# A change to a kernel

A Trainium2 kernel in Tile for eight cores. Each change is traced through the code before it is run; then its result is given, and at the end why.

## The inputs

From the reference program:

~~~python
D_MODEL = 2048
BATCH = 1
SEQ = 256
DEPTH = 1
HEAD_DIM = 128
MIX_WIDTH = D_MODEL
GDN_WIDTH = MIX_WIDTH // 2
MOBA_WIDTH = MIX_WIDTH - GDN_WIDTH
GDN_HEADS = GDN_WIDTH // HEAD_DIM
MOBA_HEADS = MOBA_WIDTH // HEAD_DIM
CONV_WIDTH = 4
GDN_CHUNK = 64
MOBA_BLOCK = 256
MOBA_TOPK = 3
MOBA_QCHUNK = 16
MEM_LEN = 256
MEM_HEADS = 4
MEM_WIDTH = MEM_HEADS * HEAD_DIM
D_FF = 4 * D_MODEL
NORM_EPS = 1e-6
IN_SPLITS = (GDN_WIDTH, GDN_WIDTH, GDN_WIDTH, GDN_WIDTH, GDN_HEADS, GDN_HEADS,
             MOBA_WIDTH, MOBA_WIDTH, MOBA_WIDTH)
IN_WIDTH = sum(IN_SPLITS)
kernel_name = 'hybrid_gdn_moba_block'
F32 = jnp.float32
_drawn_inputs = setup_float32
def setup_float32(seed: int = 0) -> dict:
    key = jax.random.key(0)
    ks = jax.random.split(key, 24)
    nrm = lambda kk, shape, fan_in: jax.random.normal(kk, shape, F32) * fan_in ** -0.5
    gain = lambda kk, n: 1.0 + 0.02 * jax.random.normal(kk, (DEPTH, n), F32)
    dt = jnp.exp(jax.random.uniform(ks[5], (DEPTH, GDN_HEADS), F32, np.log(1e-3), np.log(1e-1)))
    return {
        'x': jax.random.normal(ks[0], (BATCH, SEQ, D_MODEL), F32),
        'mem': jax.random.normal(ks[1], (BATCH, MEM_LEN, D_MODEL), F32),
        'pre_mix_norm': gain(ks[2], D_MODEL),
        'w_in': nrm(ks[3], (DEPTH, D_MODEL, IN_WIDTH), D_MODEL),
        'conv_w': nrm(ks[4], (DEPTH, CONV_WIDTH, 3 * GDN_WIDTH), CONV_WIDTH),
        'a_log': jnp.log(jax.random.uniform(ks[6], (DEPTH, GDN_HEADS), F32, 1.0, 16.0)),
        'dt_bias': dt + jnp.log(-jnp.expm1(-dt)),
        'gdn_norm_w': gain(ks[7], HEAD_DIM),
        'w_out': nrm(ks[8], (DEPTH, MIX_WIDTH, D_MODEL), MIX_WIDTH),
        'post_mix_norm': gain(ks[9], D_MODEL),
        'pre_mem_norm': gain(ks[10], D_MODEL),
        'mem_kv_norm': gain(ks[11], D_MODEL),
        'w_mq': nrm(ks[12], (DEPTH, D_MODEL, MEM_WIDTH), D_MODEL),
        'w_mk': nrm(ks[13], (DEPTH, D_MODEL, MEM_WIDTH), D_MODEL),
        'w_mv': nrm(ks[14], (DEPTH, D_MODEL, MEM_WIDTH), D_MODEL),
        'w_mo': nrm(ks[15], (DEPTH, MEM_WIDTH, D_MODEL), MEM_WIDTH),
        'post_mem_norm': gain(ks[16], D_MODEL),
        'pre_mlp_norm': gain(ks[17], D_MODEL),
        'w_up': nrm(ks[18], (DEPTH, D_MODEL, D_FF), D_MODEL),
        'w_down': nrm(ks[19], (DEPTH, D_FF, D_MODEL), D_FF),
        'post_mlp_norm': gain(ks[20], D_MODEL),
    }
def setup_float32(seed=0):
    import zlib
    import numpy as np
    out = dict(_drawn_inputs(seed))
    spreads = {}
    factors = {'gdn_norm_w': 4.431,
     'post_mix_norm': 3.825,
     'pre_mem_norm': 4.91,
     'mem_kv_norm': 3.389,
     'post_mem_norm': 45.393,
     'pre_mlp_norm': 51.857,
     'post_mlp_norm': 86.044}
    for name, (base, spread) in spreads.items():
        noise = np.random.default_rng([zlib.crc32(name.encode()), seed]).standard_normal(out[name].shape)
        drawn = base * np.exp(spread * noise) if base else spread * noise
        out[name] = __import__('jax').numpy.asarray(drawn.astype(out[name].dtype))
    for name, factor in factors.items():
        out[name] = (out[name] * factor).astype(out[name].dtype)
    return out
def setup_inputs():
    return {k: jnp.asarray(v).astype(jnp.bfloat16) for k, v in setup_float32(0).items()}
~~~

## The kernel

This version passes the check below. Parts that the changes do not touch are left out, as marked.

~~~python
import ml_dtypes
import numpy as np
import concourse.bass as bass
from concourse import mybir
F32 = mybir.dt.float32
BF = mybir.dt.bfloat16
HF = mybir.dt.float16
ACT = mybir.ActivationFunctionType
ALU = mybir.AluOpType
AX = mybir.AxisListType
S8 = ("core_a", "core_b", "hbm")
EPS = 1e-6
NEG = -1e30
D = 2048
T = 256
# ... lines 16 to 21 left out
        "w_down": (None, S8, None),
    }
# ... lines 24 to 39 stand in the diff
    strict = c > s
    bf["m_s8"] = neg(strict & (c // 8 == s // 8))
    for b in (8, 16, 32, 64):
        bf["m_c%d" % b] = neg((c // (2 * b) == s // (2 * b)) & (c // b == s // b + 1))
    bf["m_st8"] = neg(strict & (c // 8 == s // 8)).T
    bf["m_it"] = neg(c >= s).T
    q = 128 + c
    key = np.arange(256)[None, :]
    bf["negd"] = np.where(key <= q, -(q - key).astype(np.float32), NEG).astype(np.float32)
    return bf, f, hf
def _pack(d, dt):
    off, parts, n = {}, [], 0
    for k, v in d.items():
        off[k] = (n, v.shape[1])
        parts.append(v)
        n += v.shape[1]
    return off, np.ascontiguousarray(np.concatenate(parts, axis=1).astype(dt)), n
# ... lines 57 to 62 stand in the diff
    hoff, harr, hn = _pack(hfd, np.float16)
    foff, farr, fn = _pack(ffd, np.float32)
# ... lines 65 to 76 stand in the diff
        tc.sbuf_pool(name="tm", bufs=6) as tmp,
        tc.psum_pool(name="ps", bufs=8) as psp,
        nc.allow_non_contiguous_dma(reason="small loads"),
    ):
        def ps(shape=(128, 512), dt=F32):
            return psp.tile(list(shape), dt, tag="ps", name="pst")
        def sb(shape, dt, name, **kw):
            return pool.tile(list(shape), dt, name=name, tag=kw.pop("tag", name), **kw)
        SC.preload_act_table_set("natural_log_exp_and_others")
        epst = sb([128, 1], F32, "epst")
        PL.memset(epst[:], EPS)
        def rsq(dst, src, scale=1.0):
            SC.activation(dst, src, ACT.Ln, bias=epst[:, 0:1], scale=scale)
            SC.activation(dst, dst, ACT.Exp, scale=-0.5)
        def sigm(dst, src, nscale):
            SC.activation(dst, src, ACT.Exp, scale=nscale)
            SC.activation(dst, dst, ACT.Ln, bias=1.0)
            SC.activation(dst, dst, ACT.Exp, scale=-1.0)
        def tf(nm):
            return tmp.tile([128, 256], F32, name=nm, tag="f1k")
        pid = SP.partition_id()
        pida = SC.partition_id()
        paced = []
        def wload(out, in_, depth=3):
            i = SP.dma_start(out=out, in_=in_)
            if len(paced) >= depth:
                tc.add_manual_dep(i.ins, paced[-depth].ins.name, mybir.DependencyInfo(
                    mybir.DependencyClass.Sync, mybir.DependencyReason.DATA), reason="pace")
            paced.append(i)
            return i
        x_sb = sb([128, 2, D], BF, "x_sb", tag="xm")
        xv = ins["x"][0].rearrange("(j p) d -> p j d", p=128)
        wrow = sb([16, 128], BF, "wrow")
        crow = sb([12, 128], BF, "crow")
        cbh = sb([128, bn + hn], BF, "cbh")
# ... lines 112 to 164 stand in the diff
            wload(wmq[:, 4 * i:4 * i + 4], ins["w_mq"][0].rearrange("(k p) c -> p k c", p=128)[:, 4 * i:4 * i + 4])
# ... lines 166 to 171 stand in the diff
        wdnt = sb([128, 8, D], BF, "wdnt", tag="big1")
# ... lines 173 to 190 stand in the diff
        r2 = r1[:].bitcast(BF)
        o_all = h3_all[:]
        cc_ctx = tc.collective(
            replica_groups=[list(range(8))],
            shared_outs=[kv_all[:], r1[:], h3_all[:]],
            sems=sem_n,
# ... lines 197 to 209 stand in the diff
        junk2 = sb([128, 512], BF, "junk2")
        for qd in range(4):
            pt = ps([128, 4, T], BF)
            for k4 in range(4):
                kt = 4 * qd + k4
                for j in range(2):
                    PE.transpose(pt[:, k4, 128 * j:128 * j + 128], x_sb[:, j, 128 * kt:128 * kt + 128], ident)
            if qd % 2 == 0:
                DVE.tensor_tensor(
                    xT[:, 4 * qd:4 * qd + 4, :], pt[:], wcol[:, 4 * qd:4 * qd + 4].unsqueeze(2).broadcast_to([128, 4, T]), ALU.mult)
# ... lines 220 to 383 stand in the diff
                    DVE.tensor_copy(dst, src)
                else:
# ... lines 386 to 407 stand in the diff
            PE.matmul(p[:, 0:128], P2[:, 1], P2[:, 0], start=True, stop=True)
            PE.matmul(p[:, 128:256], P2[:, 0], P2[:, 1], start=True, stop=True)
            PE.matmul(p[:, 256:512], identh, X0[:].rearrange("p a b -> p (a b)"), start=True, stop=False)
            PE.matmul(p[:, 256:384], P2[:, 0], X0[:, 0], start=False, stop=False)
            PE.matmul(p[:, 384:512], P2[:, 1], X0[:, 1], start=False, stop=True)
# ... lines 413 to 418 stand in the diff
            p = ps()
            PE.matmul(p[:, 0:256], identh, P4[:, 2:4].rearrange("p a b -> p (a b)"), start=True, stop=False)
            PE.matmul(p[:, 0:128], P4[:, 0], P4[:, 2], start=False, stop=False)
            PE.matmul(p[:, 128:256], P4[:, 1], P4[:, 3], start=False, stop=True)
# ... lines 423 to 429 stand in the diff
                PE.matmul(p[:, 0:128], Cs[j][:, lv], Ds[j][:, 0], start=True, stop=True)
# ... lines 431 to 436 stand in the diff
                n = 256 if lv < 3 else 128
                PE.matmul(p[:, 0:n], identh, Ds[j][:].rearrange("p a b -> p (a b)")[:, 0:n], start=True, stop=False)
# ... lines 439 to 441 left out
                Dt = sb([128, 2, 128], HF, "D%d_%d" % (lv + 1, j), tag="D%d_%d" % (lv % 2, j))
                evac(j, Dt[:].rearrange("p a b -> p (a b)")[:, 0:n], p[:, 0:n])
# ... lines 444 to 461 stand in the diff
        DVE.tensor_copy(vn0[:], pu[:, 0:128])
        pwT = ps()
# ... lines 464 to 560 stand in the diff
        mrs = sb([128, 1], F32, "mrs")
        DVE.tensor_reduce(mrs[:], msq[:], AX.X, ALU.add)
        rsq(mrs[:], mrs[:], 1.0 / D)
        mdg = sb([128, 128], HF, "mdg")
        DVE.tensor_scalar(mdg[:], identh, mrs[:, 0:1], None, ALU.mult)
        memT = sb([128, 16, 128], HF, "memT", tag="mT")
        mem_v = mem_sb.rearrange("p (f k) -> p k f", k=16)
        for q4 in range(4):
# ... lines 569 to 571 left out
            DVE.tensor_tensor(
                memT[:, 4 * q4:4 * q4 + 4], pt[:].rearrange("p (a b) -> p a b", b=128),
                kvw[:, 4 * q4:4 * q4 + 4].unsqueeze(2).broadcast_to([128, 4, 128]), ALU.mult)
        pkv = ps()
        for kt in range(16):
            PE.matmul(pkv[:, 0:128], wmk[:, kt, :], memT[:, kt, :], start=(kt == 0), stop=(kt == 15))
        for kt in range(16):
# ... lines 579 to 581 left out
        inc = cc.remote_dma_broadcast_einops(kv_all[:], kv[:], remote_sem=sems[0], repeat="R p c -> S p R c")
        cc.wait_inc(sems[0], inc, acquire=[kv_all[:]])
        def own_sum(r):
            p = ps()
            for h in range(2):
                for ch in range(4):
                    PE.matmul(p[32 * ch:32 * ch + 32, :], CH("sel%d" % h), r[:, h, 512 * ch:512 * ch + 512],
                              start=(h == 0), stop=(h == 1), tile_position=(0, 32 * ch))
            return p
        cnt = [0]
        def row_rstd(src, scale=1.0):
# ... lines 593 to 595 left out
            SC.activation(junk[:], src, ACT.Square, scale=D ** -0.5, accum_out=ss[:])
            p = ps()
            PE.matmul(p[:, 0:1], CF("chsum"), ss[:], start=True, stop=True)
            r = sb([128, 1], F32, "rr%d" % i)
            rsq(r[:], p[:, 0:1], scale)
# ... lines 601 to 607 stand in the diff
            return o
        def scaled(src, w, nm, dt):
            h = sb([128, 512], dt, nm, tag={"h2": "C0", "h3": "P4_0"}[nm])
            DVE.tensor_tensor(h[:], src, nw[w][:], ALU.mult)
            return h
        def transp4(h, nm, dt, idn):
# ... lines 614 to 616 left out
            t = sb([128, 512], dt, nm, tag={"h2T": "C1", "h3T": "P4_1"}[nm])
            DVE.tensor_copy(t[:], p[:])
            return t
        x1 = add_norm(own_sum(r1)[:], nw["post_mix_norm"][:], xo[:], "x1")
        h2 = scaled(x1[:], "pre_mem_norm", "h2", HF)
        h2T = transp4(h2, "h2T", HF, identh)
        rq = row_rstd(x1[:])
        pq = ps()
# ... lines 625 to 661 left out
        x2 = add_norm(pca[:], nw["post_mem_norm"][:], x1[:], "x2")
        h3 = scaled(x2[:], "pre_mlp_norm", "h3", BF)
        h3T = transp4(h3, "h3T", BF, ident)
        inc = cc.remote_dma_broadcast_einops(h3_all[:], h3T[:], remote_sem=sems[3], repeat="R p c -> S p R c")
# ... lines 666 to 671 left out
        DVE.tensor_scalar(wfin[:], nw["post_mlp_norm"][:], r3s[:, 0:1], None, ALU.mult)
# ... lines 673 to 685 left out
        for h in range(2):
            for ch in range(4):
# ... lines 688 to 690 left out
                dst = fp[:, h, 512 * ch:512 * ch + 512]
# ... lines 692 to 695 left out
            inc = cc.remote_dma_broadcast_einops(r2[:, h, :], fp[:, h, :], remote_sem=sems[4 + h], rearrange="R (S a) c -> S (R a) c")
            cc.wait_inc(sems[4 + h], inc, acquire=[r2[:, h, :]])
        x3 = add_norm(own_sum(r2)[:], wfin[:], x2[:], "x3", BF, r3s[:, 1:2])
        inc = cc.remote_dma_broadcast_einops(o_all, x3[:], remote_sem=sems[6], repeat="R p c -> S p R c")
# ... lines 700 to 702 left out
        for ch in range(4):
# ... lines 704 to 706 left out
~~~

## The check

Each version is built for the chip and then run in the instruction-level simulator with its race detector on. The run must end, and the outputs must be finite and agree with the reference within bounds. A version can fail by a data race, a semaphore race, a deadlock, NaN or inf, wrong values, a read of memory that it has not written, or a refusal by the build. The simulator fills memory that was never written with NaN and refuses most reads of bytes that still belong to an earlier tile. Tile gives a tile its slot at its first write; tiles of one tag take their slots in the order in which the code first writes them, while other ready work may be reordered; a deadlock over slots is found when the kernel is built.

## Change 1, to the kernel above

~~~diff
--- before.py
+++ after.py
@@ -24,16 +24,10 @@
 def _consts():
     i = np.arange(128)
     c, s = i[:, None], i[None, :]
-    bf = {}
-    bf["ident"] = (c == s).astype(np.float32)
-    hf = {"identh": bf["ident"]}
+    bf, hf, f = {}, {}, {}
     for h in range(2):
         m = np.arange(32)[None, :]
         hf["sel%d" % h] = ((c % 16) == (m - 16 * h)).astype(np.float32)
-    hf["ones"] = np.ones((128, 128), np.float32)
-    f = {}
-    f["identf"] = (c == s).astype(np.float32)
-    f["tri"] = (c <= s).astype(np.float32)
     f["chsum"] = ((c % 32) == (s % 32)).astype(np.float32)
     def neg(mask):
         return np.where(mask, 0.0, NEG).astype(np.float32)
@@ -57,6 +51,7 @@
 def kernel(tc, ins, outs):
     nc = tc.nc
     PE, DVE, SC, PL, SP = nc.tensor, nc.vector, nc.scalar, nc.gpsimd, nc.sync
+    ET = mybir.EngineType
     out = outs[0]
     bfd, ffd, hfd = _consts()
     boff, barr, bn = _pack(bfd, ml_dtypes.bfloat16)
@@ -65,12 +60,8 @@
     cb_d = nc.inline_tensor(np.ascontiguousarray(np.concatenate([barr, harr.view(ml_dtypes.bfloat16)], axis=1)), name="cb_tab")
     cf_d = nc.inline_tensor(farr, name="cf_tab")
     slopes = np.exp2(-8.0 * np.arange(1, 9) / 8).astype(np.float32).reshape(8, 1)
-    sl_d = nc.inline_tensor(slopes, name="sl_tab")
-    oh = np.zeros((8, 16, 2), np.float32)
-    for r in range(8):
-        oh[r, r, 0] = 1.0
-        oh[r, 8 + r, 1] = 1.0
-    oh_d = nc.inline_tensor(oh, name="oh_tab")
+    hd_tab = np.concatenate([np.eye(8, dtype=np.float32), slopes], axis=1)
+    hd_d = nc.inline_tensor(np.ascontiguousarray(hd_tab), name="hd_tab")
     sem_n = 8
     with (
         tc.sbuf_pool(name="sb", bufs=1) as pool,
@@ -112,53 +103,58 @@
         cb = cbh[:, 0:bn]
         chf = cbh[:, bn:bn + hn].bitcast(HF)
         w16 = sb([128, 16, 16], BF, "w16")
+        hsc = sb([128, 2], BF, "hsc")
+        hdr = sb([128, 9], F32, "hdr")
         wi = ins["w_in"][0].rearrange("(k p) c -> p k c", p=128)
-        SC.dma_start(out=wrow[0:16, :], in_=ins["pre_mix_norm"][0].rearrange("(k p) -> k p", p=128))
-        SC.dma_start(out=cbh[:], in_=cb_d[:])
+        win = sb([128, 7, 16, 128], BF, "win", tag="big1")
+        order = [("k", 1024), ("v", 2048), ("q", 0), ("mk", 5136), ("mq", 4112), ("z", 3072), ("mv", 6160)]
+        W = {nm: win[:, gi] for gi, (nm, off) in enumerate(order)}
+        offs = dict(order)
+        def load_w(nm):
+            SP.dma_start(out=W[nm], in_=wi[:, :, bass.ds(pid * 128 + offs[nm], 128)])
+        SC.dma_start(out=wrow[:], in_=ins["pre_mix_norm"][0].rearrange("(k p) -> k p", p=128))
         SC.dma_start(out=crow[:], in_=ins["conv_w"][0].rearrange("t (g c) -> g t c", g=3)[:, :, bass.ds(pida * 128, 128)])
         for qd in range(4):
             SP.dma_start(out=x_sb[:, :, 512 * qd:512 * (qd + 1)], in_=xv[:, :, 512 * qd:512 * (qd + 1)])
         SP.dma_start(out=w16[:], in_=wi[:, :, 4096:4112])
-        win = sb([128, 7, 16, 128], BF, "win", tag="big1")
-        order = [("k", 1024), ("v", 2048), ("q", 0), ("mk", 5136), ("mq", 4112), ("mv", 6160), ("z", 3072)]
-        W = {}
-        selab = sb([16, 2], F32, "selab")
-        hsc = sb([128, 2], BF, "hsc")
-        slope = sb([128, 1], F32, "slope")
-        gnw = sb([128, 128], BF, "gnw")
+        load_w("k")
+        SC.dma_start(out=hdr[:], in_=hd_d[bass.ds(pida, 1), :].broadcast_to([128, 9]))
+        SC.dma_start(out=hsc[:, 0:1], in_=ins["a_log"][0:1, bass.ds(pida, 1)].broadcast_to([128, 1]))
+        SC.dma_start(out=hsc[:, 1:2], in_=ins["dt_bias"][0:1, bass.ds(pida, 1)].broadcast_to([128, 1]))
+        SP.dma_start(out=cbh[:], in_=cb_d[:])
+        load_w("v")
+        load_w("q")
+        load_w("mk")
+        gnw = sb([128, 1], BF, "gnw")
+        SP.dma_start(out=gnw[:], in_=ins["gdn_norm_w"][0].rearrange("(p o) -> p o", o=1))
+        load_w("mq")
+        load_w("z")
+        wout = sb([128, 2, D], BF, "wout")
+        wload(wout[:, 0], ins["w_out"][0][bass.ds(pid * 128, 128), :])
+        load_w("mv")
+        wload(wout[:, 1], ins["w_out"][0][bass.ds(pid * 128 + 1024, 128), :])
         cf = sb([128, fn], F32, "cf")
-        for gi, (nm, off) in enumerate(order):
-            SP.dma_start(out=win[:, gi], in_=wi[:, :, bass.ds(pid * 128 + off, 128)])
-            W[nm] = win[:, gi]
-            if gi == 0:
-                SP.dma_start(out=cf[:], in_=cf_d[:])
-                SP.dma_start(out=selab[:], in_=oh_d[bass.ds(pid, 1)].rearrange("o a b -> (o a) b"))
-                SP.dma_start(out=hsc[:, 0:1], in_=ins["a_log"][0:1, bass.ds(pid, 1)].broadcast_to([128, 1]))
-                SP.dma_start(out=hsc[:, 1:2], in_=ins["dt_bias"][0:1, bass.ds(pid, 1)].broadcast_to([128, 1]))
-            if gi == 2:
-                SP.dma_start(out=slope[:], in_=sl_d[bass.ds(pid, 1), :].broadcast_to([128, 1]))
-                SP.dma_start(out=gnw[:], in_=ins["gdn_norm_w"][0:1, :].broadcast_to([128, 128]))
-        wout = sb([128, 2, D], BF, "wout")
-        for i in range(2):
-            wload(wout[:, i], ins["w_out"][0][bass.ds(pid * 128 + 1024 * i, 128), :])
+        SP.dma_start(out=cf[:], in_=cf_d[:])
+        xo = sb([128, 512], BF, "xo")
+        nw = {}
+        xr = ins["x"][0].rearrange("(h t) d -> h t d", h=2)
+        def load_norm(nm):
+            t = sb([128, 512], BF, nm)
+            SP.dma_start(out=t[:], in_=ins[nm][0:1, :].rearrange("o (c f) -> c o f", f=512).broadcast_to([4, 32, 512]))
+            nw[nm] = t
         memw = sb([128, 2, D], BF, "memw", tag="xm")
         mem_sb = memw[:, 0]
         wload(mem_sb, ins["mem"][0])
+        kvw = sb([128, 16], BF, "kvw")
+        SP.dma_start(out=kvw[:], in_=ins["mem_kv_norm"][0].rearrange("(p k) -> p k", k=16))
         wmk = memw[:, 1].rearrange("p (k c) -> p k c", c=128)
         wload(wmk, ins["w_mk"][0].rearrange("(p k) c -> p k c", k=16))
         wmv = sb([128, 16, 128], BF, "wmv")
         wload(wmv[:], ins["w_mv"][0].rearrange("(p k) c -> p k c", k=16))
-        kvw = sb([128, 16], BF, "kvw")
-        SP.dma_start(out=kvw[:], in_=ins["mem_kv_norm"][0].rearrange("(p k) -> p k", k=16))
-        xo = sb([128, 512], BF, "xo")
-        nw = {}
-        xr = ins["x"][0].rearrange("(h t) d -> h t d", h=2)
         for ch in range(4):
             SP.dma_start(out=xo[32 * ch:32 * ch + 32, :], in_=xr[:, bass.ds(pid * 16, 16), 512 * ch:512 * ch + 512])
-        for nm in ("post_mix_norm", "pre_mem_norm", "post_mem_norm", "pre_mlp_norm", "post_mlp_norm"):
-            t = sb([128, 512], BF, nm)
-            SP.dma_start(out=t[:], in_=ins[nm][0:1, :].rearrange("o (c f) -> c o f", f=512).broadcast_to([4, 32, 512]))
-            nw[nm] = t
+        load_norm("post_mix_norm")
+        load_norm("pre_mem_norm")
         wmem = sb([128, 2, 4 * D], BF, "wmem")
         wmq = wmem[:, 0].rearrange("p (k c) -> p k c", c=512)
         for i in range(4):
@@ -166,6 +162,8 @@
         wmo = wmem[:, 1].rearrange("p (k c) -> p k c", c=D)
         for i in range(4):
             wload(wmo[:, i], ins["w_mo"][0][128 * i:128 * i + 128, :])
+        load_norm("post_mem_norm")
+        load_norm("pre_mlp_norm")
         wup = sb([128, 16, 1024], BF, "wup")
         for i in range(8):
             wload(wup[:, 2 * i:2 * i + 2], ins["w_up"][0].rearrange("(k p) c -> p k c", p=128)[:, 2 * i:2 * i + 2])
@@ -173,18 +171,16 @@
         wdn = [wdnt[:, i] for i in range(8)]
         for i in range(8):
             wload(wdn[i], ins["w_down"][0][128 * i:128 * i + 128, :])
+        load_norm("post_mlp_norm")
         def CB(nm):
             o, n = boff[nm]
             return cb[:, o:o + n]
-        def CF(nm, m=1):
+        def CF(nm):
             o, n = foff[nm]
-            return cf[:, o:o + n * m]
+            return cf[:, o:o + n]
         def CH(nm):
             o, n = hoff[nm]
             return chf[:, o:o + n]
-        ident = CB("ident")
-        identh = CH("identh")
-        identf = CF("identf")
         kv_all = sb([128, 8, 256], HF, "kv_all")
         r1 = sb([128, 2, D], HF, "r1")
         h3_all = sb([128, 8, 512], BF, "h3_all")
@@ -197,13 +193,40 @@
         )
         cc = cc_ctx.__enter__()
         sems = list(cc.sems)
+        ms = tc.manual_schedule(engines={ET.PE, ET.DVE, ET.Activation, ET.Pool})
+        ms.__enter__()
+        idt = sb([128, 128], BF, "ident")
+        PL.memset(idt[:], 0.0)
+        PL.affine_select(out=idt[:], in_=idt[:], pattern=[[-1, 128]], compare_op=ALU.not_equal, fill=1.0, base=0, channel_multiplier=1)
+        ident = idt[:]
+        idth = sb([128, 128], HF, "identh")
+        PL.tensor_copy(idth[:], ident)
+        identh = idth[:]
+        onef = sb([128, 128], F32, "onef")
+        PL.memset(onef[:], 1.0)
+        onesh = sb([128, 128], HF, "onesh")
+        PL.memset(onesh[:], 1.0)
+        trif = sb([128, 128], F32, "trif")
+        PL.affine_select(out=trif[:], in_=onef[:], pattern=[[1, 128]], compare_op=ALU.is_ge, fill=0.0, base=0, channel_multiplier=-1)
+        idtf = sb([128, 128], F32, "identf")
+        PL.tensor_copy(idtf[:], ident)
+        identf = idtf[:]
+        raws = {}
+        for nm in ("k", "v", "q"):
+            raws[nm] = sb([128, 3 + T], HF, "raw_" + nm)
+            PL.memset(raws[nm][:, 0:3], 0.0)
         wcol = sb([128, 28], F32, "wcol")
         pw = ps([128, 1024], BF)
-        PE.transpose(pw[:, 0:16], wrow[0:16, :], ident[0:16, 0:16])
+        PE.transpose(pw[:, 0:16], wrow[:], ident[0:16, 0:16])
         DVE.tensor_copy(wcol[:, 0:16], pw[:, 0:16])
-        pw2 = ps([128, 1024], BF)
-        PE.transpose(pw2[:, 0:12], crow[:], ident[0:12, 0:12])
-        DVE.tensor_copy(wcol[:, 16:28], pw2[:, 0:12])
+        PE.transpose(pw[:, 16:28], crow[:], ident[0:12, 0:12])
+        DVE.tensor_copy(wcol[:, 16:28], pw[:, 16:28])
+        diag = {}
+        for gi, nm in ((1, "k"), (2, "v"), (0, "q")):
+            dg = sb([128, 4, 128], HF, "diag_" + nm)
+            for tap in range(4):
+                PL.tensor_scalar(dg[:, tap], identh, wcol[:, 16 + 4 * gi + tap:17 + 4 * gi + tap], None, ALU.mult)
+            diag[nm] = dg
         xT = sb([128, 16, T], HF, "xT", tag="send")
         ssx = sb([128, 2, 4], F32, "ssx")
         junk = sb([128, 512], BF, "junk")
@@ -220,164 +243,216 @@
             else:
                 for k4 in range(4):
                     SC.activation(xT[:, 4 * qd + k4, :], pt[:, k4, :], ACT.Copy, scale=wcol[:, 4 * qd + k4:4 * qd + k4 + 1])
-        for qd in range(4):
             SC.activation(junk[:], x_sb[:, 0, 512 * qd:512 * qd + 512], ACT.Square, accum_out=ssx[:, 0, qd:qd + 1])
             xs = x_sb[:, 1, 512 * qd:512 * qd + 512]
             DVE.scalar_tensor_tensor(junk2[:], xs, 1.0, xs, ALU.mult, ALU.mult, accum_out=ssx[:, 1, qd:qd + 1])
         rstd = sb([128, 2], F32, "rstd")
         DVE.tensor_reduce(rstd[:], ssx[:], AX.X, ALU.add)
         rsq(rstd[:], rstd[:], 1.0 / D)
-        prb = ps([128, 512])
-        rsb = tf("rsb")[:].rearrange("p (a b) -> p a b", b=128)
-        for j in range(2):
-            DVE.tensor_copy(rsb[:, j], rstd[:, j:j + 1].broadcast_to([128, 128]))
-            PE.matmul(prb[:, 128 * j:128 * j + 128], rsb[:, j], identf, start=True, stop=True)
-        rbc = sb([128, T], F32, "rbc")
-        DVE.tensor_copy(rbc[:], prb[:, 0:T])
+        def mm_proj(p, nm, k0, k1):
+            for kt in range(k0, k1):
+                PE.matmul(p[:, 0:T], W[nm][:, kt, :], xT[:, kt, :], start=(kt == 0), stop=(kt == 15))
         pg = ps()
-        for kt in range(16):
-            PE.matmul(pg[0:16, 0:T], w16[:, kt, :], xT[:, kt, :], start=(kt == 0), stop=(kt == 15))
-        gr = tf("gr")[0:16, :]
-        DVE.tensor_tensor(gr, pg[0:16, 0:T], rbc[0:16, :], ALU.mult)
-        selb = sb([16, 128], F32, "selb")
-        DVE.tensor_copy(selb[:], selab[:, 1:2].broadcast_to([16, 128]))
-        pb = ps()
-        PE.matmul(pb[:, 0:T], selb[:], gr, start=True, stop=True)
-        for j in range(2):
-            PE.matmul(pb[:, T + 2 * j:T + 2 * j + 2], gr[:, 128 * j:128 * j + 128], selab[:], start=True, stop=True)
+        for j in range(2):
+            for kt in range(16):
+                PE.matmul(pg[:, 16 * j:16 * j + 16], xT[:, kt, 128 * j:128 * j + 128], w16[:, kt, :], start=(kt == 0), stop=(kt == 15))
+        pk = ps()
+        mm_proj(pk, "k", 0, 8)
         dtb = sb([128, 1], F32, "dtb")
         DVE.tensor_copy(dtb[:], hsc[:, 1:2])
         nexpa = sb([128, 1], F32, "nexpa")
         SC.activation(nexpa[:], hsc[:, 0:1], ACT.Exp)
+        rdg = tf("rdg")
+        prb = ps()
+        for j in range(2):
+            DVE.tensor_scalar(rdg[:, 128 * j:128 * j + 128], identf, rstd[:, j:j + 1], None, ALU.mult)
+        PE.matmul(prb[:, 0:T], onef[:], rdg[:], start=True, stop=True)
+        mm_proj(pk, "k", 8, 16)
+        rbc = sb([128, T], F32, "rbc")
+        SC.activation(rbc[:], prb[:, 0:T], ACT.Copy)
+        gs = sb([128, 2, 2, 8], F32, "gs")
+        for j in range(2):
+            DVE.scalar_tensor_tensor(gs[:, j], pg[:, 16 * j:16 * j + 16].rearrange("p (a b) -> p a b", b=8), rstd[:, j:j + 1],
+                                     hdr[:, 0:8].unsqueeze(1).broadcast_to([128, 2, 8]), ALU.mult, ALU.mult)
         ab = sb([128, 2, 2], F32, "ab")
-        DVE.tensor_copy(ab[:].rearrange("p a b -> p (a b)"), pb[:, T:T + 4])
-        u = sb([128, 2], F32, "u")
-        DVE.tensor_scalar(u[:], ab[:, :, 0], dtb[:, 0:1], None, ALU.add)
-        ua = sb([128, 2], F32, "ua")
-        DVE.scalar_tensor_tensor(ua[:], u[:], -1.0, u[:], ALU.mult, ALU.max)
-        ue = sb([128, 2], F32, "ue")
+        DVE.tensor_reduce(ab[:], gs[:], AX.X, ALU.add)
+        DVE.tensor_scalar(ab[:, :, 0], ab[:, :, 0], dtb[:, 0:1], None, ALU.add)
+        DVE.tensor_scalar(ab[:, :, 1], ab[:, :, 1], -1.0, None, ALU.mult)
+        ua = sb([128, 2, 2], F32, "ua")
+        DVE.scalar_tensor_tensor(ua[:], ab[:], -1.0, ab[:], ALU.mult, ALU.max)
+        ue = sb([128, 2, 2], F32, "ue")
         SC.activation(ue[:], ua[:], ACT.Exp, scale=-1.0)
-        ul = sb([128, 2], F32, "ul")
-        SC.activation(ul[:], ue[:], ACT.Ln, bias=1.0)
+        SC.activation(ue[:], ue[:], ACT.Ln, bias=1.0)
+        DVE.tensor_tensor(raws["k"][:, 3:3 + T], pk[:, 0:T], rbc[:], ALU.mult)
+        def conv_T(nm):
+            p = ps()
+            for tap in range(4):
+                PE.matmul(p[:, 0:T], diag[nm][:, tap], raws[nm][:, tap:tap + T], start=(tap == 0), stop=(tap == 3))
+            return p
+        pck = conv_T("k")
+        sp = sb([128, 2, 2], F32, "sp")
+        DVE.scalar_tensor_tensor(sp[:], ab[:], 0.0, ue[:], ALU.max, ALU.add)
         g = sb([128, 2], F32, "g")
-        DVE.scalar_tensor_tensor(g[:], u[:], 0.0, ul[:], ALU.max, ALU.add)
-        DVE.tensor_scalar(g[:], g[:], nexpa[:, 0:1], -1.0, ALU.mult, ALU.mult)
-        beta_bc = sb([128, T], F32, "beta_bc")
-        sigm(beta_bc[:], pb[:, 0:T], -1.0)
-        beta = sb([128, 2], F32, "beta")
-        sigm(beta[:], ab[:, :, 1], -1.0)
-        gb = tf("gb")[:].rearrange("p (a b) -> p a b", b=128)
+        DVE.tensor_scalar(g[:], sp[:, :, 0], nexpa[:, 0:1], -1.0, ALU.mult, ALU.mult)
+        lnb = sb([128, 2], F32, "lnb")
+        DVE.tensor_scalar(lnb[:], sp[:, :, 1], -1.0, None, ALU.mult)
+        R = sb([128, 2, 2, 128], F32, "Rg", tag="da0")
+        for j in range(2):
+            DVE.tensor_scalar(R[:, j, 1], trif[:], g[:, j:j + 1], None, ALU.mult)
+            DVE.scalar_tensor_tensor(R[:, j, 0], identf, lnb[:, j:j + 1], R[:, j, 1], ALU.mult, ALU.add)
+        thk = tf("thk")
+        sigm(thk[:], pck[:, 0:T], -1.0)
         pG = ps()
+        PE.matmul(pG[:], onef[:], R[:].rearrange("p a b c -> p (a b c)"), start=True, stop=True)
         pc = ps()
-        for j in range(2):
-            DVE.tensor_copy(gb[:, j], g[:, j:j + 1].broadcast_to([128, 128]))
-            PE.matmul(pG[:, 128 * j:128 * j + 128], gb[:, j], CF("tri"), start=True, stop=True)
-            PE.matmul(pc[:, j:j + 1], CF("tri"), g[:, j:j + 1], start=True, stop=True)
-        Gb = sb([128, 2, 128], F32, "Gb")
-        DVE.tensor_copy(Gb[:].rearrange("p a b -> p (a b)"), pG[:, 0:T])
+        PE.matmul(pc[:, 0:2], trif[:], g[:], start=True, stop=True)
+        pv = ps()
+        mm_proj(pv, "v", 0, 8)
+        s_k = tf("s_k")
+        DVE.tensor_tensor(s_k[:], pck[:, 0:T], thk[:], ALU.mult)
         Gc = sb([128, 2], F32, "Gc")
         DVE.tensor_copy(Gc[:], pc[:, 0:2])
-        eG = sb([128, 2], F32, "eG")
-        SC.activation(eG[:], Gc[:], ACT.Exp)
-        eTail = sb([128, 2], F32, "eTail")
-        for j in range(2):
-            SC.activation(eTail[:, j:j + 1], Gc[:, j:j + 1], ACT.Exp, scale=-1.0, bias=Gb[:, j, 127:128])
+        Gp = sb([128, 2], F32, "Gp")
+        DVE.tensor_tensor(Gp[:], Gc[:], lnb[:], ALU.add)
+        sqk = sb([128, T], BF, "sq_k")
+        SC.activation(sqk[:], s_k[:], ACT.Square)
         eGb = sb([128, 128], F32, "eGb")
-        SC.activation(eGb[:], Gb[:, 1], ACT.Exp)
+        SC.activation(eGb[:], pG[:, 384:512], ACT.Exp)
+        kbs = sb([128, 2], F32, "kbs")
+        SC.activation(kbs[:], Gp[:], ACT.Exp)
+        beta = sb([128, 2], F32, "beta")
+        SC.activation(beta[:], lnb[:], ACT.Exp)
+        def l2rows(sq):
+            p = ps()
+            PE.matmul(p[:, 0:T], onesh[:], sq[:], start=True, stop=True)
+            return p
+        pnk = l2rows(sqk)
+        mm_proj(pv, "v", 8, 16)
         dec = []
-        for j in range(2):
-            da = sb([128, 7, 128], F32, "da%d" % j)
-            o0 = boff["m_s8"][0]
+        o0, o1 = boff["m_s8"][0], boff["m_st8"][0]
+        for j in range(2):
+            da = sb([128, 7, 128], F32, "dc%d" % j, tag="da%d" % (1 + j))
             DVE.scalar_tensor_tensor(
-                da[:, 0:5], Gb[:, j].unsqueeze(1).broadcast_to([128, 5, 128]), Gc[:, j:j + 1],
+                da[:, 0:5], pG[:, 256 * j + 128:256 * j + 256].unsqueeze(1).broadcast_to([128, 5, 128]), Gp[:, j:j + 1],
                 cb[:, o0:o0 + 640].rearrange("p (a b) -> p a b", b=128), ALU.subtract, ALU.subtract, reverse1=True)
-            o1 = boff["m_st8"][0]
             DVE.scalar_tensor_tensor(
-                da[:, 5:7], Gb[:, j].unsqueeze(1).broadcast_to([128, 2, 128]), Gc[:, j:j + 1],
+                da[:, 5:7], pG[:, 256 * j:256 * j + 256].rearrange("p (a b) -> p a b", b=128), Gc[:, j:j + 1],
                 cb[:, o1:o1 + 256].rearrange("p (a b) -> p a b", b=128), ALU.subtract, ALU.add)
-            SC.activation(da[:], da[:], ACT.Exp)
             dec.append(da)
-        diag = {}
-        for gi, nm in enumerate(("q", "k", "v")):
-            dg = sb([128, 4, 128], HF, "diag_" + nm)
+        rnk = tf("rnk")
+        rsq(rnk[:], pnk[:, 0:T])
+        for j in range(2):
+            SC.activation(dec[j][:], dec[j][:], ACT.Exp)
+        kh = sb([128, T], HF, "h_k")
+        DVE.tensor_tensor(kh[:], s_k[:], rnk[:], ALU.mult)
+        DVE.tensor_tensor(raws["v"][:, 3:3 + T], pv[:, 0:T], rbc[:], ALU.mult)
+        pgr, ptk = ps(), ps([128, 2, 128], HF)
+        for j in range(2):
+            cs = slice(128 * j, 128 * j + 128)
+            PE.matmul(pgr[:, cs], kh[:, cs], kh[:, cs], start=True, stop=True)
+        for j in range(2):
+            PE.transpose(ptk[:, j], kh[:, 128 * j:128 * j + 128], identh)
+        pcv = ps()
+        for j in range(2):
             for tap in range(4):
-                PL.tensor_scalar(dg[:, tap], identh, wcol[:, 16 + 4 * gi + tap:17 + 4 * gi + tap], None, ALU.mult)
-            diag[nm] = dg
-        def proj_T(nm):
-            p = ps()
-            for kt in range(16):
-                PE.matmul(p[:, 0:T], W[nm][:, kt, :], xT[:, kt, :], start=(kt == 0), stop=(kt == 15))
-            return p
-        def raw(nm):
-            p = proj_T(nm)
-            r = sb([128, 3 + T], HF, "raw_" + nm)
-            PL.memset(r[:, 0:3], 0.0)
-            DVE.tensor_tensor(r[:, 3:3 + T], p[:, 0:T], rbc[:], ALU.mult)
-            return r
-        def silu_T(nm):
-            r = raw(nm)
-            p = ps()
-            for tap in range(4):
-                PE.matmul(p[:, 0:T], diag[nm][:, tap], r[:, tap:tap + T], start=(tap == 0), stop=(tap == 3))
-            th = tf("th_" + nm)
-            sigm(th[:], p[:, 0:T], -1.0)
-            s = tf("s_" + nm)
-            DVE.tensor_tensor(s[:], p[:, 0:T], th[:], ALU.mult)
-            return s
-        def norm_T(s, nm, scale):
-            sq = sb([128, T], HF, "sq_" + nm)
-            SC.activation(sq[:], s[:], ACT.Square)
-            p = ps()
-            PE.matmul(p[:, 0:T], CH("ones"), sq[:], start=True, stop=True)
-            rn = tf("rn_" + nm)
-            rsq(rn[:], p[:, 0:T])
-            h = sb([128, T], HF, "h_" + nm)
-            DVE.scalar_tensor_tensor(h[:], s[:], scale, rn[:], ALU.mult, ALU.mult)
-            return h
-        s_k = silu_T("k")
-        kh = norm_T(s_k, "k", 1.0)
-        kb = sb([128, T], HF, "kb")
-        DVE.tensor_tensor(kb[:], kh[:], beta_bc[:], ALU.mult)
-        grams = []
-        M0s, Cs, U0s = [], [], []
+                PE.matmul(pcv[:, 128 * j:128 * j + 128], raws["v"][:, 128 * j + tap:128 * j + tap + 128], diag["v"][:, tap], start=(tap == 0), stop=(tap == 3))
+        MUs, Cs, X0s = [], [], []
         for j in range(2):
             cs = slice(128 * j, 128 * j + 128)
-            p = ps()
-            PE.matmul(p[:, 0:128], kb[:, cs], kh[:, cs], start=True, stop=True)
-            PE.matmul(p[:, 128:256], kh[:, cs], kb[:, cs], start=True, stop=True)
             MU = sb([128, 2, 128], HF, "MU%d" % j)
-            DVE.tensor_tensor(MU[:, 0], p[:, 0:128], dec[j][:, 0], ALU.mult)
-            DVE.tensor_tensor(MU[:, 1], p[:, 128:256], dec[j][:, 5], ALU.mult)
-            C = sb([128, 4, 128], HF, "C%d" % j)
-            DVE.tensor_tensor(C[:], p[:, 0:128].unsqueeze(1).broadcast_to([128, 4, 128]), dec[j][:, 1:5], ALU.mult)
-            M0s.append(MU)
-            Cs.append(C)
+            DVE.tensor_tensor(MU[:, 0], pgr[:, cs], dec[j][:, 0], ALU.mult)
+            DVE.tensor_tensor(MU[:, 1], pgr[:, cs], dec[j][:, 5], ALU.mult)
+            MUs.append(MU)
+        thv = tf("thv")
+        sigm(thv[:], pcv[:, 0:T], -1.0)
         kbg, ktl = [], []
-        ptk = ps([128, 4, 128], HF)
-        for j in range(2):
-            cs = slice(128 * j, 128 * j + 128)
-            PE.transpose(ptk[:, 2 * j], kb[:, cs], identh)
-            PE.transpose(ptk[:, 2 * j + 1], kh[:, cs], identh)
         for j in range(2):
             a = sb([128, 128], HF, "kbg%d" % j)
-            SC.activation(a[:], ptk[:, 2 * j], ACT.Copy, scale=eG[:, j:j + 1])
+            SC.activation(a[:], ptk[:, j], ACT.Copy, scale=kbs[:, j:j + 1])
             b = sb([128, 128], HF, "ktl%d" % j)
-            SC.activation(b[:], ptk[:, 2 * j + 1], ACT.Copy, scale=eTail[:, j:j + 1])
+            SC.activation(b[:], ptk[:, j], ACT.Copy, scale=dec[j][:, 6, 127:128])
             kbg.append(a)
             ktl.append(b)
-        r_v = raw("v")
-        vb = []
-        for j in range(2):
-            p = ps()
-            for tap in range(4):
-                PE.matmul(p[:, 0:128], r_v[:, 128 * j + tap:128 * j + tap + 128], diag["v"][:, tap], start=(tap == 0), stop=(tap == 3))
-            th = tf("thv%d" % j)[:, 0:128]
-            sigm(th, p[:, 0:128], -1.0)
-            sv = tf("sv%d" % j)[:, 0:128]
-            DVE.tensor_tensor(sv, p[:, 0:128], th, ALU.mult)
-            v = sb([128, 128], HF, "vb%d" % j)
-            DVE.tensor_scalar(v[:], sv, beta[:, j:j + 1], None, ALU.mult)
-            vb.append(v)
+        pq, pmk, pmq, pz = {}, {}, {}, {}
+        qh = sb([128, T], HF, "h_q")
+        mkT = sb([128, T], HF, "mkT")
+        mqT = sb([128, T], HF, "mqT")
+        def proj_items(d, nm):
+            def f(kt):
+                if kt == 0:
+                    d["p"] = ps()
+                mm_proj(d["p"], nm, kt, kt + 1)
+            return [lambda kt=kt: f(kt) for kt in range(16)]
+        st = {}
+        def q_raw():
+            DVE.tensor_tensor(raws["q"][:, 3:3 + T], pq["p"][:, 0:T], rbc[:], ALU.mult)
+        def q_conv():
+            st["pcq"] = conv_T("q")
+            st["thq"] = tf("thq")
+            sigm(st["thq"][:], st["pcq"][:, 0:T], -1.0)
+            st["sq"] = tf("s_q")
+            DVE.tensor_tensor(st["sq"][:], st["pcq"][:, 0:T], st["thq"][:], ALU.mult)
+            st["sqq"] = sb([128, T], BF, "sq_q")
+            SC.activation(st["sqq"][:], st["sq"][:], ACT.Square)
+        def q_norm():
+            p = l2rows(st["sqq"])
+            rn = tf("rnq")
+            rsq(rn[:], p[:, 0:T])
+            DVE.scalar_tensor_tensor(qh[:], st["sq"][:], 128.0 ** -0.5, rn[:], ALU.mult, ALU.mult)
+        AT = [sb([128, 128], HF, "AT%d" % j) for j in range(2)]
+        qg = sb([128, 128], HF, "qg")
+        def q_att():
+            p = ps()
+            for j in range(2):
+                cs = slice(128 * j, 128 * j + 128)
+                PE.matmul(p[:, cs], kh[:, cs], qh[:, cs], start=True, stop=True)
+            for j in range(2):
+                DVE.tensor_tensor(AT[j][:], p[:, 128 * j:128 * j + 128], dec[j][:, 6], ALU.mult)
+            DVE.tensor_tensor(qg[:], qh[:, 128:256], eGb[:], ALU.mult)
+        abias = sb([128, 256], BF, "abias")
+        PL.tensor_scalar(abias[:], CB("negd"), hdr[:, 8:9], None, ALU.mult)
+        Pj = []
+        def mk_ev():
+            DVE.tensor_tensor(mkT[:], pmk["p"][:, 0:T], rbc[:], ALU.mult)
+        def mq_ev():
+            DVE.scalar_tensor_tensor(mqT[:], pmq["p"][:, 0:T], 128.0 ** -0.5, rbc[:], ALU.mult, ALU.mult)
+        def moba_sc():
+            for j in range(2):
+                n = 128 * (j + 1)
+                p = ps()
+                PE.matmul(p[:, 0:n], ident, abias[:, 256 - n:256], start=True, stop=False)
+                PE.matmul(p[:, 0:n], mqT[:, 128 * j:128 * j + 128], mkT[:, 0:n], start=False, stop=True)
+                mx = sb([128, 1], F32, "mx%d" % j)
+                DVE.tensor_reduce(mx[:], p[:, 0:n], AX.X, ALU.max, negate=True)
+                pr = tf("pr%d" % j)
+                rs = sb([128, 1], F32, "rs%d" % j)
+                SC.activation(pr[:, 0:n], p[:, 0:n], ACT.Exp, bias=mx[:, 0:1], accum_out=rs[:])
+                DVE.reciprocal(rs[:], rs[:])
+                pn = sb([128, 256], HF, "pn%d" % j)
+                DVE.tensor_scalar(pn[:, 0:n], pr[:, 0:n], rs[:, 0:1], None, ALU.mult)
+                Pj.append(pn)
+        PT = sb([128, 3, 128], HF, "PT")
+        def moba_pt():
+            ppt = ps([128, 3, 128], HF)
+            PE.transpose(ppt[:, 0], Pj[0][:, 0:128], identh)
+            PE.transpose(ppt[:, 1], Pj[1][:, 0:128], identh)
+            PE.transpose(ppt[:, 2], Pj[1][:, 128:256], identh)
+            DVE.tensor_copy(PT[:], ppt[:])
+        zr = sb([128, T], F32, "zr", tag="diag_k")
+        zs = sb([128, T], F32, "zs", tag="diag_v")
+        def z_ev():
+            DVE.tensor_tensor(zr[:], pz["p"][:, 0:T], rbc[:], ALU.mult)
+            sigm(zs[:], zr[:], -1.0)
+            DVE.scalar_tensor_tensor(zr[:], zr[:], gnwf[:, 0:1], zs[:], ALU.mult, ALU.mult)
+        gnwf = sb([128, 1], F32, "gnwf")
+        Q, MK, MQ, Z = proj_items(pq, "q"), proj_items(pmk, "mk"), proj_items(pmq, "mq"), proj_items(pz, "z")
+        fq = Q + [q_raw] + MK[0:5] + [q_conv] + MK[5:14] + [q_norm] + MK[14:] + [mk_ev] + MQ[0:5] + [q_att] + MQ[5:] + [mq_ev]
+        fpos = [0]
+        def fill(n):
+            while n > 0 and fpos[0] < len(fq):
+                fq[fpos[0]]()
+                fpos[0] += 1
+                n -= 1
         def evac(j, dst, src, scale=None):
             if j == 0:
                 if scale is None:
@@ -386,22 +461,27 @@
                     DVE.tensor_scalar(dst, src, scale, None, ALU.mult)
             else:
                 SC.activation(dst, src, ACT.Copy, scale=1.0 if scale is None else scale)
-        X0s = []
+        fill(4)
         for j in range(2):
             X0 = sb([128, 2, 128], HF, "X0_%d" % j)
             for i in range(2):
-                DVE.tensor_tensor(X0[:, i], identh, M0s[j][:, 1 - i], ALU.subtract)
+                DVE.tensor_tensor(X0[:, i], identh, MUs[j][:, 1 - i], ALU.subtract)
             X0s.append(X0)
         P2s = []
         for j in range(2):
-            MU = M0s[j]
+            MU = MUs[j]
             p = ps()
             PE.matmul(p[:, 0:128], MU[:, 1], MU[:, 0], start=True, stop=True)
             PE.matmul(p[:, 128:256], MU[:, 0], MU[:, 1], start=True, stop=True)
             P2 = sb([128, 2, 128], HF, "P2_%d" % j)
             evac(j, P2[:].rearrange("p a b -> p (a b)"), p[:, 0:256])
             P2s.append(P2)
-        P4s, X1s = [], []
+        fill(4)
+        for j in range(2):
+            C = sb([128, 4, 128], HF, "C%d" % j)
+            DVE.tensor_tensor(C[:], pgr[:, 128 * j:128 * j + 128].unsqueeze(1).broadcast_to([128, 4, 128]), dec[j][:, 1:5], ALU.mult)
+            Cs.append(C)
+        P4s = []
         for j in range(2):
             P2, X0 = P2s[j], X0s[j]
             p = ps()
@@ -413,6 +493,14 @@
             P4 = sb([128, 4, 128], HF, "P4_%d" % j)
             evac(j, P4[:].rearrange("p a b -> p (a b)"), p[:])
             P4s.append(P4)
+        fill(5)
+        sv = tf("sv")
+        DVE.tensor_tensor(sv[:], pcv[:, 0:T], thv[:], ALU.mult)
+        vb = []
+        for j in range(2):
+            v = sb([128, 128], HF, "vb%d" % j)
+            DVE.tensor_scalar(v[:], sv[:, 128 * j:128 * j + 128], beta[:, j:j + 1], None, ALU.mult)
+            vb.append(v)
         Ds = []
         for j in range(2):
             P4 = P4s[j]
@@ -423,7 +511,9 @@
             Dt = sb([128, 2, 128], HF, "D0_%d" % j, tag="D1_%d" % j)
             evac(j, Dt[:].rearrange("p a b -> p (a b)"), p[:, 0:256])
             Ds.append(Dt)
+        DVE.tensor_copy(gnwf[:], gnw[:])
         for lv in range(4):
+            fill(5)
             Ys = []
             for j in range(2):
                 p = ps()
@@ -431,6 +521,7 @@
                 Y = sb([128, 128], HF, "Y%d_%d" % (lv, j), tag="Y%d_%d" % (lv % 2, j))
                 evac(j, Y[:], p[:, 0:128], -1.0)
                 Ys.append(Y)
+            fill(5)
             Dn = []
             for j in range(2):
                 p = ps()
@@ -444,18 +535,7 @@
                 Dn.append(Dt)
             Ds = Dn
         TT = [Ds[0][:, 0], Ds[1][:, 0]]
-        s_q = silu_T("q")
-        qh = norm_T(s_q, "q", 128.0 ** -0.5)
-        AT = []
-        for j in range(2):
-            cs = slice(128 * j, 128 * j + 128)
-            p = ps()
-            PE.matmul(p[:, 0:128], kh[:, cs], qh[:, cs], start=True, stop=True)
-            a = sb([128, 128], HF, "AT%d" % j)
-            DVE.tensor_tensor(a[:], p[:, 0:128], dec[j][:, 6], ALU.mult)
-            AT.append(a)
-        qg = sb([128, 128], HF, "qg")
-        DVE.tensor_tensor(qg[:], qh[:, 128:256], eGb[:], ALU.mult)
+        fill(100)
         pu = ps()
         PE.matmul(pu[:, 0:128], TT[0], vb[0][:], start=True, stop=True)
         vn0 = sb([128, 128], HF, "vn0")
@@ -464,97 +544,78 @@
         PE.matmul(pwT[:, 0:128], kbg[1][:], TT[1], start=True, stop=True)
         nwT = sb([128, 128], HF, "nwT")
         SC.activation(nwT[:], pwT[:, 0:128], ACT.Copy, scale=-1.0)
+        moba_sc()
         pS = ps()
         PE.matmul(pS[:, 0:128], ktl[0][:], vn0[:], start=True, stop=True)
         S1 = sb([128, 128], HF, "S1")
         DVE.tensor_copy(S1[:], pS[:, 0:128])
-        po = [ps(), ps()]
-        PE.matmul(po[0][:, 0:128], AT[0][:], vn0[:], start=True, stop=True)
         pv1 = ps()
         PE.matmul(pv1[:, 0:128], TT[1], vb[1][:], start=True, stop=False)
+        for f in Z[0:4]:
+            f()
         PE.matmul(pv1[:, 0:128], nwT[:], S1[:], start=False, stop=True)
         vn1 = sb([128, 128], HF, "vn1")
         DVE.tensor_copy(vn1[:], pv1[:, 0:128])
-        PE.matmul(po[1][:, 0:128], qg[:], S1[:], start=True, stop=False)
-        PE.matmul(po[1][:, 0:128], AT[1][:], vn1[:], start=False, stop=True)
-        mkT = sb([128, T], HF, "mkT")
-        p = proj_T("mk")
-        DVE.tensor_tensor(mkT[:], p[:, 0:T], rbc[:], ALU.mult)
-        mqT = sb([128, T], HF, "mqT")
-        p = proj_T("mq")
-        DVE.scalar_tensor_tensor(mqT[:], p[:, 0:T], 128.0 ** -0.5, rbc[:], ALU.mult, ALU.mult)
-        abias = sb([128, 256], BF, "abias")
-        PL.tensor_scalar(abias[:], CB("negd"), slope[:, 0:1], None, ALU.mult)
+        moba_pt()
+        po = ps()
+        PE.matmul(po[:, 0:128], vn0[:], AT[0][:], start=True, stop=True)
+        PE.matmul(po[:, 128:256], S1[:], qg[:], start=True, stop=False)
+        for f in Z[4:8]:
+            f()
+        PE.matmul(po[:, 128:256], vn1[:], AT[1][:], start=False, stop=True)
+        sqo = sb([128, T], BF, "sq_o", tag="sq_k")
+        SC.activation(sqo[:], po[:, 0:T], ACT.Square, scale=128.0 ** -0.5)
+        for f in Z[8:12]:
+            f()
+        pno = l2rows(sqo)
+        rno = tf("rno")
+        rsq(rno[:], pno[:, 0:T])
+        for f in Z[12:]:
+            f()
+        z_ev()
+        on = tf("on")
+        DVE.tensor_tensor(on[:], po[:, 0:T], rno[:], ALU.mult)
+        yT = sb([128, 2, T], HF, "yT", tag="junk2")
+        DVE.tensor_tensor(yT[:, 0], on[:], zr[:], ALU.mult)
+        mixp = sb([128, 2, D], HF, "mixp", tag="send")
+        pm = []
+        for ch in range(4):
+            p = ps()
+            PE.matmul(p[:], yT[:, 0, 0:128], wout[:, 0, 512 * ch:512 * ch + 512], start=True, stop=False)
+            pm.append(p)
+        pmv = ps()
+        for j in range(2):
+            for kt in range(16):
+                PE.matmul(pmv[:, 128 * j:128 * j + 128], xT[:, kt, 128 * j:128 * j + 128], W["mv"][:, kt, :], start=(kt == 0), stop=(kt == 15))
         mv = sb([128, 2, 128], HF, "mv")
-        p = ps()
-        for j in range(2):
-            for kt in range(16):
-                PE.matmul(p[:, 128 * j:128 * j + 128], xT[:, kt, 128 * j:128 * j + 128], W["mv"][:, kt, :], start=(kt == 0), stop=(kt == 15))
-        for j in range(2):
-            SC.activation(mv[:, j], p[:, 128 * j:128 * j + 128], ACT.Copy, scale=rstd[:, j:j + 1])
-        Pj = []
-        for j in range(2):
-            n = 128 * (j + 1)
-            p = ps()
-            PE.matmul(p[:, 0:n], ident, abias[:, 256 - n:256], start=True, stop=False)
-            PE.matmul(p[:, 0:n], mqT[:, 128 * j:128 * j + 128], mkT[:, 0:n], start=False, stop=True)
-            mx = sb([128, 1], F32, "mx%d" % j)
-            DVE.tensor_reduce(mx[:], p[:, 0:n], AX.X, ALU.max, negate=True)
-            pr = tf("pr%d" % j)
-            rs = sb([128, 1], F32, "rs%d" % j)
-            SC.activation(pr[:, 0:n], p[:, 0:n], ACT.Exp, bias=mx[:, 0:1], accum_out=rs[:])
-            DVE.reciprocal(rs[:], rs[:])
-            pn = sb([128, 256], HF, "pn%d" % j, tag="MU%d" % j)
-            DVE.tensor_scalar(pn[:, 0:n], pr[:, 0:n], rs[:, 0:1], None, ALU.mult)
-            Pj.append(pn)
-        yT = sb([128, 2, T], HF, "yT", tag="junk2")
-        ppt = ps([128, 3, 128], HF)
-        PE.transpose(ppt[:, 0], Pj[0][:, 0:128], identh)
-        PE.transpose(ppt[:, 1], Pj[1][:, 0:128], identh)
-        PE.transpose(ppt[:, 2], Pj[1][:, 128:256], identh)
-        PT = sb([128, 3, 128], HF, "PT")
-        DVE.tensor_copy(PT[:], ppt[:])
+        SC.activation(mv[:, 0], pmv[:, 0:128], ACT.Copy, scale=rstd[:, 0:1])
+        DVE.tensor_scalar(mv[:, 1], pmv[:, 128:256], rstd[:, 1:2], None, ALU.mult)
         pmo = ps()
         PE.matmul(pmo[:, 0:128], mv[:, 0], PT[:, 0], start=True, stop=True)
         PE.matmul(pmo[:, 128:256], mv[:, 0], PT[:, 1], start=True, stop=False)
         PE.matmul(pmo[:, 128:256], mv[:, 1], PT[:, 2], start=False, stop=True)
-        SC.activation(yT[:, 1], pmo[:, 0:256], ACT.Copy)
-        pz = ps()
-        for j in range(2):
-            for kt in range(16):
-                PE.matmul(pz[:, 128 * j:128 * j + 128], xT[:, kt, 128 * j:128 * j + 128], W["z"][:, kt, :], start=(kt == 0), stop=(kt == 15))
-        hr = sb([128, 2], F32, "hr")
-        DVE.tensor_scalar(hr[:], rstd[:], -1.0, None, ALU.mult)
-        for j in range(2):
-            zz = tf("zz%d" % j)[:, 0:128]
-            sigm(zz, pz[:, 128 * j:128 * j + 128], hr[:, j:j + 1])
-            zw = tf("zw%d" % j)[:, 0:128]
-            DVE.scalar_tensor_tensor(zw, pz[:, 128 * j:128 * j + 128], rstd[:, j:j + 1], gnw[:], ALU.mult, ALU.mult)
-            G = sb([128, 128], F32, "G%d" % j)
-            DVE.tensor_tensor(G[:], zw, zz, ALU.mult)
-            sq = tf("osq%d" % j)[:, 0:128]
-            ms = sb([128, 1], F32, "oms%d" % j)
-            SC.activation(sq, po[j][:, 0:128], ACT.Square, scale=128.0 ** -0.5, accum_out=ms[:])
-            ro = sb([128, 1], F32, "oro%d" % j)
-            rsq(ro[:], ms[:])
-            y = sb([128, 128], HF, "y%d" % j)
-            DVE.scalar_tensor_tensor(y[:], po[j][:, 0:128], ro[:, 0:1], G[:], ALU.mult, ALU.mult)
-            py = ps([128, 128], HF)
-            PE.transpose(py[:], y[:], identh)
-            DVE.tensor_copy(yT[:, 0, 128 * j:128 * j + 128], py[:])
-        mixp = sb([128, 2, D], HF, "mixp", tag="send")
-        for h in range(2):
-            for ch in range(4):
-                p = ps()
-                for br in (1, 0):
-                    PE.matmul(p[:], yT[:, br, 128 * h:128 * h + 128], wout[:, br, 512 * ch:512 * ch + 512], start=(br == 1), stop=(br == 0))
-                dst = mixp[:, h, 512 * ch:512 * ch + 512]
-                if ch % 2 == 0:
-                    DVE.tensor_copy(dst, p[:])
-                else:
-                    SC.activation(dst, p[:], ACT.Copy)
+        SC.activation(yT[:, 1, 0:128], pmo[:, 0:128], ACT.Copy)
+        DVE.tensor_copy(yT[:, 1, 128:256], pmo[:, 128:256])
+        def mix_ev(h, ch, p):
+            dst = mixp[:, h, 512 * ch:512 * ch + 512]
+            if ch % 2 == 0:
+                DVE.tensor_copy(dst, p[:])
+            else:
+                SC.activation(dst, p[:], ACT.Copy)
+        def mix_send(h):
             inc = cc.remote_dma_broadcast_einops(r1[:, h, :], mixp[:, h, :], remote_sem=sems[1 + h], rearrange="R (S a) c -> S (R a) c")
             cc.wait_inc(sems[1 + h], inc, acquire=[r1[:, h, :]])
+        for ch in range(4):
+            PE.matmul(pm[ch][:], yT[:, 1, 0:128], wout[:, 1, 512 * ch:512 * ch + 512], start=False, stop=True)
+            mix_ev(0, ch, pm[ch])
+        for ch in range(4):
+            p = ps()
+            for br in (0, 1):
+                PE.matmul(p[:], yT[:, br, 128:256], wout[:, br, 512 * ch:512 * ch + 512], start=(br == 0), stop=(br == 1))
+            mix_ev(1, ch, p)
+        ms.__exit__(None, None, None)
+        mix_send(0)
+        mix_send(1)
         msq = sb([128, 4], F32, "msq")
         for qd in range(4):
             SC.activation(junk[:], mem_sb[:, 512 * qd:512 * qd + 512], ACT.Square, accum_out=msq[:, qd:qd + 1])
@@ -601,7 +662,7 @@
             return r
         def add_norm(src, w, base, nm, dt=F32, scale=1.0):
             r = row_rstd(src, scale)
-            t = sb([128, 512], F32, "t_" + nm, tag={"x1": "da0", "x2": "da1", "x3": "da0"}[nm])
+            t = sb([128, 512], F32, "t_" + nm, tag={"x1": "da1", "x2": "da2", "x3": "da1"}[nm])
             DVE.scalar_tensor_tensor(t[:], src, r[:, 0:1], w, ALU.mult, ALU.mult)
             o = t if dt == F32 else sb([128, 512], dt, nm, tag="diag_q")
             DVE.tensor_tensor(o[:], t[:], base, ALU.add)
~~~

### Trace

1. Hunks in order.
- `_consts`: drops `ident`, `identh`, `ones`, `identf` and `tri` from the tables.
- `hd_tab` [8, 9] replaces the `sl` and `oh` tables.
- Loads are reordered. `win` slots 5 and 6 become z and mv, `gnw` is [128,1], and `hsc`/`hdr` move to the SC queue.
- `manual_schedule` over PE, DVE, Activation and Pool. Identity, ones and tri are built on Pool; `pw` takes both small transposes.
- Gates use transposed products; `R` has tag da0, the decays da1 and da2.
- One gram per chunk in `pgr`. The q/mk/mq projections become fillers between solver steps.
- Output is built transposed in `po`; `zr`/`zs` reuse tags diag_k and diag_v; `pm` opens four groups early.
- Both mix sends move after the manual section; add_norm tags become da1 and da2.

2. Constants. `affine_select(out=idt[:] ... pattern=[[-1, 128]], compare_op=ALU.not_equal, fill=1.0, channel_multiplier=1)` evaluates p - i: nonzero keeps 0, zero gets 1, an identity. `trif` evaluates i - p >= 0 and keeps 1 there, the old `c <= s`. These are SBUF tiles, legal for Pool. In the bf table `m_s8` now starts at 0, followed by four `m_c` masks (640 columns), then `m_st8`, `m_it` (256) and `negd`. Both contiguous slices still hold. `CH("sel%d")` and `CF("chsum")` remain in their tables.

3. Loads and slots. Does a blocked SP load sit ahead of something needed to unblock it? `memw` (tag xm) waits for `x_sb`, whose readers need `x_sb`, `wcol` (from `wrow`, `crow` on SC) and on-chip `ident`. `wdnt` (tag big1) waits for `win`, last read by the mv projection. All seven `load_w` calls, `cbh`, `gnw` and both `wout` halves come before `wload(mem_sb, ...)`. `load_norm("post_mlp_norm")` is written behind `wdnt` in the code, but its reader is the tail. Pacing points only backward. No cycle.

4. Gates. `pg[:, 16*j:16*j+16]` is [128 tokens, 16]. Columns 0..7 are a and 8..15 are b, matching the old `oh[r, r, 0]` and `oh[r, 8 + r, 1]`. Multiplication by `rstd` and the one-hot `hdr[:, 0:8]`, then a sum over 8, gives `ab[:, j, a/b]`. After +dt on a and negation on b, `max(ab,0) + ln(1+exp(-|ab|))` is softplus of both. `g` = -softplus·exp(a_log), and `lnb` = -softplus(-b) = ln sigmoid(b). `beta` = exp(lnb) agrees with the old sigmoid.

5. `prb`: ones^T times diag(rstd) puts rstd[t] on every row, so `rbc` is right. It interrupts the `pk` group after kt 7. Is the partial sum lost? The Trainium skill's PSUM page says a starting matmul clears written-bits in its own bank and quadrants. `prb` and `pk` are separate live tiles in separate banks, so kt 8 adds.

6. Decays. `R[:, j, 1] = trif*g` sums to G[s]; `R[:, j, 0]` adds `identf*lnb`, giving G[s]+lnb[s]. `pG` is 4·128 = 512 fp32, one bank. Columns 256j+128 on hold G, columns 256j on hold G+lnb. `da[:, 0:5]` = mask + Gp[row] - G[col], carrying beta of the row as `kb` did. `da[:, 5]` = (G+lnb)[col] - Gc[row] + mask carries beta of the column; `da[:, 6]` takes plain G. MU and C therefore match the old products with one gram kh·kh, and AT, from `kh` and `qh`, matches its old one. `dec[j][:, 6, 127:128]` has mask 0 on every row (127 >= s) and equals the old `eTail`. `kbs` = exp(Gc+lnb) replaces eG times beta. `pG[:, 384:512]` is G of chunk 1, as `eGb` needs. Each DVE op here has at most one PSUM tensor input, legal.

7. Mixed types. `l2rows` multiplies fp16 `onesh` with bf16 `sqk`. The passing version multiplies bf16 `w16` with fp16 `xT`, so that pairing builds. Squares rounded to bf16 and summed over 128 lose little. Accumulators remain fp32.

8. PSUM slots, eight, in program order. At the second P2 product the live tiles are `pgr`, `pcv`, `pq` and two P2 outputs: 5. `pgr` frees at C, `pcv` at `sv`. Within the levels there are one or two projections, one conv/norm/att tile and two solver tiles, at most 5. In the tail there are four `pm`, `pmv` and `pmo`: 6; `po` and `pz` were read by then. Each release precedes the next need in engine program order, so no slot cycle.

9. Fillers. `fq` has 16+1+5+1+9+1+2+1+5+1+11+1 = 54 items. Calls give 4+4+5+8·5 = 53; `fill(100)` runs the last, `mq_ev`. First trip Q0-3; level 0 runs Q13-15, `q_raw`, MK0, then MK1-4, `q_conv`; the last trip ends with MQ15. `q_raw` precedes `q_conv`, `q_conv` precedes `q_norm`, and `q_att` follows `q_norm`. `moba_sc` comes after `mq_ev`. `gnwf` is written before `z_ev`. Is `Pj` filled before `moba_pt`? Yes, two appends in `moba_sc`.

10. tmp slots, six: rdg, thk, s_k, rnk, thv, sv, thq, s_q, rnq, pr0, pr1, rno, on. thv is read by sv before thq is written. No more than four are live together.

11. Transposed output. `matmul(po[:, 0:128], vn0, AT[0])` gives [v, time]; `S1` against `qg` plus `vn1` against `AT[1]` gives the second half. The second start clears bits over finished columns 0..127, not data. The mean square over v by `onesh`, scaled by 1/128, broadcasts to all partitions. `gnwf[:, 0:1]` is per v channel, which is now the partition. `pv1` stays open across Z matmuls, in another bank.

12. Mix. `pm[ch]` starts with branch 0 and finishes with branch 1 after `yT[:, 1, 0:128]` is written. `pmv` and `pmo` are each read by ACT and DVE in one bank, which could collide if unordered. Tile tracks same-bank pairs of two engines within one tile and serializes them. `mixp` (tag send) is first written after the last `xT` read in `pmv`.

13. Reused tags. `zr`/`zs` are 1024 B, equal to diag_k/diag_v, whose last reads are the convs. `sqo` follows `sqk`; `yT` follows `junk2`. `t_x3` reuses da1 after x1 served x2, and base x2 is in da2. Space: about 5.5 KiB added (constants 2304, da 2048, pn 1024) against about 6.5 KiB removed (`Gb`, `beta_bc`, `kb`, `selb`, `G`, `y`, `gnw`, tables), so it does not grow.

14. Sends. Sems 1 and 2 keep one increment and wait each, and each `mix_send(h)` follows its four evacuations. Whether lines 625 to 661 still use a removed table or the da tags is unseen.

15. Weighing: no step reached a fault. The riskiest new access is the shifted beta inside `pG`/`dec`, closed by the slice `pG[:, 256*j:256*j+256]` matching the (a, b) order of `R`. Next is strict engine order over eight banks, closed by a peak of six. The forecast is a pass, with residual doubt over the manual section and unseen lines.

Verdict before the run: it passes the check (chance of passing: 80 in 100).

### Result

The version passed the check.

## Why change 1 passed

A near version was refused by the build:

~~~text
ValueError: Not enough space for pool "tm" with 6 kb per partition, max_allocated=0 in MemoryType.SB. There was 5.375 kb per partition left
Pool allocated at kernel.py:82
~~~

From that version to this one:

~~~diff
--- before.py
+++ after.py
@@ -439,6 +439,6 @@
             PE.transpose(ppt[:, 2], Pj[1][:, 128:256], identh)
             DVE.tensor_copy(PT[:], ppt[:])
-        zr = sb([128, T], F32, "zr", tag="da3")
-        zs = sb([128, T], F32, "zs", tag="da4")
+        zr = sb([128, T], F32, "zr", tag="diag_k")
+        zs = sb([128, T], F32, "zs", tag="diag_v")
         def z_ev():
             DVE.tensor_tensor(zr[:], pz["p"][:, 0:T], rbc[:], ALU.mult)
~~~

One place where this change could have broken, as the near version shows, is SBUF space. The rule comes from the message: pool "tm" needs 6 kb per partition, which is its six `f1k` slots of [128, 256] F32 at 1 KiB each.

With `zr` and `zs` on tags of their own, da3 and da4, 5.375 kb was left, 0.625 short. Each of those tiles is 256 x 4 = 1024 B, so the two new tags cost 2 KiB.

The passing version writes `zr = sb([128, T], F32, "zr", tag="diag_k")` and the same for `zs` with `diag_v`. The old holders are [128, 4, 128] HF, also 1024 B, so neither slot grows. That leaves 5.375 + 2 = 7.375 kb, enough for the 6 with 1.375 over.

The sharing is sound in time. `diag["k"]` is last read by `conv_T("k")` and `diag["v"]` by the `pcv` loop. `zr` and `zs` are first written in `z_ev()`, called after `moba_pt()`. Both stand earlier in program order, and Tile orders the reuse.

The rest holds too. The 54 filler items run in order, with `fill(100)` taking the last, so `mq_ev` precedes `moba_sc()`. The layout of `R` matches the slices of `pG`.

The trace in hindsight. The forecast was right. Step 13 decided it: it saw that `zr`/`zs` are "1024 B, equal to diag_k/diag_v", and that the convs read those last. Its totals recount closely: the three additions it lists are 2304 + 2048 + 1024 = 5376 B, which is 5.25 KiB against its "about 5.5", and the tiles and tables it lists as removed come to 6656 B, which is 6.5 KiB. It did not say how thin the margin was, 1.375 kb, which only the near version's message gives. Step 15 named the shifted beta as the riskiest access; the refusal shows that space was a real risk as well. The result settles the doubts over the manual section and, for this run, over lines 625 to 661, which step 14 left unseen. The bank serialization in step 12 passed in the simulator; not run on a chip.

To carry over. When a rewrite adds tiles to a nearly full SBUF pool, check that each tile placed on an old tag fits that slot's bytes and is first written after the old tile's last read; here two 1 KiB tiles on new tags would have left the next pool 0.625 kb short.
